# A change to a kernel

A Trainium2 kernel in Tile. Each change is traced through the code before it is run; then its result is given, and at the end why.

## The inputs

From the reference program:

~~~python
D_MODEL = 1024
BATCH = 1
SEQ = 1024
DEPTH = 2
N_MIXERS = 2
CONV_WIDTH = 31
HGRN_HEADS = 8
HGRN_DK = D_MODEL // HGRN_HEADS
HGRN_DV = D_MODEL // HGRN_HEADS
FORGET_DIM = HGRN_HEADS * HGRN_DK
CHUNK = 64
D_FF = 4 * D_MODEL
N_CONV_LAYERS = (DEPTH + 1) // 2
N_HGRN_LAYERS = DEPTH // 2
EPS = 1e-6
kernel_name = "hybrid_conformer_hgrn2_adaln_encoder"
_drawn_inputs = setup_inputs
def setup_inputs(seed: int = 0) -> dict:
    key = jax.random.key(seed)
    ks = jax.random.split(key, 20)
    f32 = jnp.float32
    D = D_MODEL
    def nrm(k, shape, scale):
        return jax.random.normal(k, shape, f32) * scale
    return {
        "x": nrm(ks[0], (BATCH, SEQ, D), 1.0),
        "c": nrm(ks[1], (BATCH, D), 1.0),
        "norm1_g": 1.0 + nrm(ks[2], (DEPTH, D), 0.05),
        "norm2_g": 1.0 + nrm(ks[3], (DEPTH, D), 0.05),
        "ada_w": nrm(ks[4], (DEPTH, D, 6 * D), 0.5 * D ** -0.5),
        "ada_b": nrm(ks[5], (DEPTH, 6 * D), 0.01),
        "mlp_w1": nrm(ks[6], (DEPTH, D, D_FF), D ** -0.5),
        "mlp_w2": nrm(ks[7], (DEPTH, D_FF, D), D_FF ** -0.5),
        "conv_w_in": nrm(ks[8], (N_CONV_LAYERS, D, 2 * D), D ** -0.5),
        "conv_dw_w": nrm(ks[9], (N_CONV_LAYERS, CONV_WIDTH, D), CONV_WIDTH ** -0.5),
        "conv_dw_b": nrm(ks[10], (N_CONV_LAYERS, D), 0.01),
        "conv_ln_g": 1.0 + nrm(ks[11], (N_CONV_LAYERS, D), 0.05),
        "conv_ln_b": nrm(ks[12], (N_CONV_LAYERS, D), 0.01),
        "conv_w_out": nrm(ks[13], (N_CONV_LAYERS, D, D), D ** -0.5),
        "hgrn_w_in": nrm(ks[14], (N_HGRN_LAYERS, D, 5 * D), D ** -0.5),
        "hgrn_lb_logits": nrm(ks[15], (DEPTH, FORGET_DIM), 0.5),
        "hgrn_gn_g": 1.0 + nrm(ks[16], (N_HGRN_LAYERS, D), 0.05),
        "hgrn_w_out": nrm(ks[17], (N_HGRN_LAYERS, D, D), D ** -0.5),
        "final_g": 1.0 + nrm(ks[18], (D,), 0.05),
    }
def setup_inputs(seed=0):
    import zlib
    import numpy as np
    out = dict(_drawn_inputs(seed))
    spreads = {}
    factors = {'norm1_g': 3.638,
     'conv_dw_b': 8.0,
     'conv_ln_g': 4.896,
     'conv_ln_b': 8.0,
     'hgrn_lb_logits': 6.935,
     'hgrn_gn_g': 6.413}
    for name, (base, spread) in spreads.items():
        noise = np.random.default_rng([zlib.crc32(name.encode()), seed]).standard_normal(out[name].shape)
        drawn = base * np.exp(spread * noise) if base else spread * noise
        out[name] = __import__('jax').numpy.asarray(drawn.astype(out[name].dtype))
    for name, factor in factors.items():
        out[name] = (out[name] * factor).astype(out[name].dtype)
    return out
~~~

## The kernel

This version passes the check below. Parts that the changes do not touch are left out, as marked.

~~~python
import itertools
import concourse.bass as bass
import numpy as np
from concourse import mybir
F32 = mybir.dt.float32
F32R = mybir.dt.float32r
U8 = mybir.dt.uint8
I32 = mybir.dt.int32
AF = mybir.ActivationFunctionType
ALU = mybir.AluOpType
P = 128
D = 1024
T = 1024
NB = D // P
H = 512
NH = 8
FF = 4 * D
FC = 4
NCHUNK = FF // P // FC
# ... lines 20 to 22 left out
UW = T // 2 + PAD
EPS = 1e-6
C = 128
NC = T // C
LEVELS = [1, 2, 4, 8, 16, 32, 64]
GATES = [[], [0], [], [1], [], [2], [], [3], [4, 5, 6, 7]]
QUOTA = [5] + [17] * 7 + [5, 10, 10, 10, 10, 10, 13]
NORM = 3
VSPLIT = 72
AT = [(1, 0, 8), (2, 0, 5), (2, 0, 6)]
# ... lines 33 to 41 stand in the diff
ADA_PE = [(0, 2)]
_VECS = [("c", 8), ("norm1_g", 16), ("norm2_g", 16), ("conv_dw_b", 8), ("conv_ln_g", 8), ("conv_ln_b", 8),
         ("hgrn_lb_logits", 16), ("hgrn_gn_g", 8), ("final_g", 8)]
VOFF = {}
_o = 0
for _n, _c in _VECS:
# ... lines 48 to 50 left out
class K:
    def __init__(self, tc, ins, out):
        self.tc, self.nc, self.ins, self.out = tc, tc.nc, ins, out
        self.uid = self.ndg = 0
        self.pin = self.pins = self.stay = False
        self.turn = {"acc": 0, "aux": 0}
        self.pq = self.kept = None
    def nm(self, s):
        self.uid += 1
        return f"{s}_{self.uid}"
    def t512(self, s="t"):
        return self.tp.tile([P, H], F32, tag="t", name=self.nm(s))
    def bank(self, tag):
        self.turn[tag] = (self.turn[tag] + 1) % 4
        pool = self.pq if self.pq is not None and self.turn[tag] == 3 else self.pp
        return pool.tile([P, H], F32, tag=tag, name=self.nm(tag))
    def acc(self):
        return self.bank("acc")
    def aux(self):
        return self.bank("aux")
# ... lines 71 to 148 stand in the diff
        for k in range(n):
            hi, lo = acts[k][:, 0], acts[k][:, 1]
            wh, wl = (t[:, cols] for t in w[k])
            if among and k in among:
                among[k]()
            m = self.nc.tensor.matmul(ps, wh, hi, start=(k == 0), stop=False)
            if among and k in among:
                self.tc.keep_in_program_order(m)
            self.nc.tensor.matmul(ps, wh, lo, start=False, stop=False)
            self.nc.tensor.matmul(ps, wl, hi, start=False, stop=(k == n - 1))
    def mm3_paced(self, ps, w, acts, swap=False):
        n = len(acts)
        for k in range(n):
            hi, lo = acts[k] if swap else (acts[k][:, 0], acts[k][:, 1])
            wh, wl = w[k]
            for i, (a, b) in enumerate(((wh, hi), (wh, lo), (wl, hi))):
                m = self.nc.tensor.matmul(ps, a, b, start=(k == 0 and i == 0), stop=(k == n - 1 and i == 2))
                if self.pin or self.pins and k + i == 0:
# ... lines 167 to 169 left out
    def split(self, dst, src, eng=None):
        self.nc.scalar.copy(out=dst[:, 0], in_=src)
        return (eng or self.nc.vector).tensor_tensor(out=dst[:, 1], in0=src, in1=dst[:, 0].bitcast(F32),
                                                     op=ALU.subtract)
    def setup(self):
# ... lines 175 to 187 left out
        self.mod = cp.tile([P, 2, 6, NB], F32, name="mod")
        self.AB = cp.tile([P, 2, 2, NB], F32, name="AB")
# ... lines 190 to 193 left out
    def V(self, name, layer=0):
# ... lines 195 to 204 left out
    def load_masks(self):
        nc = self.nc
        self.masks = self.cp.tile([P, len(LEVELS), P], U8, name="masks")
        st = self.ada_tile(2)[:, 0:len(LEVELS) * P]
        nc.sync.dma_start(out=st, in_=self.ins["masks"])
        nc.scalar.copy(out=self.masks.rearrange("p l t -> p (l t)"), in_=st)
    def lower_bounds(self):
        nc, cp = self.nc, self.cp
        l0, l1 = self.V("hgrn_lb_logits", 0), self.V("hgrn_lb_logits", 1)
        w = cp.tile([P, 5, NB], F32, name="lbw")
        e = w[:, 0:2]
        nc.vector.tensor_tensor(out=w[:, 2], in0=l0, in1=l1, op=ALU.max)
        nc.vector.tensor_tensor(out=w[:, 0], in0=l0, in1=w[:, 2], op=ALU.subtract)
        nc.vector.tensor_tensor(out=w[:, 1], in0=l1, in1=w[:, 2], op=ALU.subtract)
        nc.scalar.activation(out=e, in_=e, func=AF.Exp)
        nc.vector.tensor_tensor(out=w[:, 2], in0=w[:, 0], in1=w[:, 1], op=ALU.add)
        nc.vector.reciprocal(out=w[:, 2], in_=w[:, 2])
        nc.vector.tensor_tensor(out=w[:, 0], in0=w[:, 0], in1=w[:, 2], op=ALU.mult)
        nc.vector.tensor_tensor(out=w[:, 1], in0=w[:, 1], in1=w[:, 2], op=ALU.mult)
        nc.vector.tensor_tensor(out=w[:, 1], in0=w[:, 0], in1=w[:, 1], op=ALU.add)
        nc.vector.tensor_tensor(out=w[:, 3], in0=w[:, 1], in1=w[:, 0], op=ALU.subtract)
# ... lines 226 to 231 stand in the diff
    def cond_rows(self, bufs):
        nc = self.nc
        out = self.sp.tile([P, D], F32, tag="cond", name=self.nm("cond"), bufs=1) if bufs else self.ada_tile(bufs)
        if self.kept is not None:
            nc.sync.dma_start(out=out, in_=self.kept.broadcast_to([P, D]))
            return out
        self.kept = self.dp.tile([1, D], F32, name="kept")
        for s in range(2):
            c, v = (self.t512(t)[0:1] for t in ("c", "silu"))
            nc.sync.dma_start(out=c, in_=self.ins["c"][:, self.hs(s)])
            nc.scalar.activation(out=v, in_=c, func=AF.Sigmoid)
            nc.vector.tensor_tensor(out=v, in0=c, in1=v, op=ALU.mult)
            ps = self.aux()
            nc.tensor.matmul(ps, self.ones_m[0:1], v, start=True, stop=True)
            nc.scalar.copy(out=out[:, self.hs(s)], in_=ps)
        nc.sync.dma_start(out=self.kept, in_=out[0:1])
        return out
    def ada(self, layer, part, cond, tile, eng="vector", late=False):
        nc = self.nc
        for b in range(NB):
            if layer == part == 0 and b == NB - 1:
                eng = "vector"
            raw = tile()
# ... lines 255 to 277 left out
    def ada_pe(self, layer, part, steps):
        nc = self.nc
        w = self.ins["ada_w"].rearrange("(k p) n -> p k n", p=P)
        ps = [self.acc() for _ in range(2)]
        for k in range(NB):
            raw = self.hp.tile([P, D], F32, tag="h", name=self.nm("raw"))
# ... lines 284 to 291 left out
        rows = []
# ... lines 293 to 296 left out
        ps = self.aux()
        for b in range(NB):
            nc.tensor.matmul(ps[:, b:b + 1], rows[b], self.ones_c[0:1], start=True, stop=True)
        self.ada_done(layer, part, ps[:, 0:NB], 0, NB)
        yield
    def ada_done(self, layer, part, src, b, n, eng=None):
        nc = self.nc
        o = (layer * 6 + part) * NB + b
        m = self.mod[:, layer, part, b:b + n]
        eng = eng or nc.vector
        eng.tensor_tensor(out=m, in0=src, in1=self.adab[:, o:o + n], op=ALU.add)
        if part in (1, 4):
            g = self.V("norm1_g" if part == 1 else "norm2_g", layer)[:, b:b + n]
            ab = self.AB[:, layer, part // 4, b:b + n]
            if eng is nc.vector:
                eng.scalar_tensor_tensor(out=ab, in0=m, scalar=1.0, in1=g, op0=ALU.add, op1=ALU.mult)
            else:
                eng.tensor_tensor(out=ab, in0=m, in1=g, op=ALU.mult)
                eng.tensor_tensor(out=ab, in0=ab, in1=g, op=ALU.add)
    def adas(self, items, bufs):
# ... lines 317 to 322 stand in the diff
        nc = self.nc
        ri = r.bitcast(I32)
        nc.vector.tensor_scalar(out=ri, in0=v.bitcast(I32), scalar1=1, scalar2=None, op0=ALU.logical_shift_right)
        nc.vector.tensor_scalar(out=ri, in0=ri, scalar1=-1, scalar2=0x5f3759df, op0=ALU.mult, op1=ALU.add)
        for _ in range(3):
            nc.vector.tensor_tensor(out=q, in0=r, in1=r, op=ALU.mult)
            nc.vector.scalar_tensor_tensor(out=q, in0=v, scalar=-0.5, in1=q, op0=ALU.mult, op1=ALU.mult)
            nc.vector.scalar_tensor_tensor(out=r, in0=q, scalar=1.5, in1=r, op0=ALU.add, op1=ALU.mult)
    def newton(self, ps, n=4):
        w = self.rp.tile([P, 3, 8], F32, tag="r", name=self.nm("rw"))
        v, r, q = (w[:, i, 0:n] for i in range(3))
        self.nc.vector.tensor_scalar(out=v, in0=ps[:, 0:n], scalar1=EPS, scalar2=None, op0=ALU.add)
        self.newton_rsqrt(r, v, q)
        return r
    def spread(self, r):
        nc = self.nc
        n = r.shape[-1]
# ... lines 340 to 346 left out
    def token_sums(self, ps, sq, pin=False):
# ... lines 348 to 352 left out
    def sumsq(self, srcs, npool=0, late=False):
# ... lines 354 to 356 left out
        for i in sorted(range(len(srcs)), key=lambda i: (i % n, i)):
# ... lines 358 to 362 left out
            eng, acc = (nc.vector, a) if i < n else (nc.gpsimd, pa)
# ... lines 364 to 372 left out
    def hs(self, s):
        return s if isinstance(s, slice) else slice(s * H, (s + 1) * H)
    def stages(self, srcs, npool=0, ps=None):
        st = {}
        acc = None
        n = srcs[0].shape[-1]
        for i, x in enumerate(srcs):
            sq = self.qp.tile([P, H], F32, tag="sq", name=self.nm("sq"))[:, 0:n]
            self.nc.scalar.activation(out=sq, in_=x, func=AF.Square)
            if i:
                eng = self.nc.gpsimd if i < npool else self.nc.vector
                eng.tensor_tensor(out=acc, in0=acc, in1=sq, op=ALU.add)
            else:
                acc = sq
        def sums():
            st["ps"] = self.aux() if ps is None else ps
            self.token_sums(st["ps"], acc, True)
# ... lines 390 to 401 stand in the diff
    def mod_scale(self, layer, n, s, b, r):
        t = self.t512("h")
        i = self.nc.vector.scalar_tensor_tensor(out=t, in0=self.x[b][:, self.hs(s)],
                                                scalar=self.AB[:, layer, n, b:b + 1], in1=r, op0=ALU.mult, op1=ALU.mult)
        return t, i
    def mod_split(self, layer, n, b, t):
        shift = self.gcol(layer, 3 * n, b)
        h = self.hp.tile([P, 2, H], F32R, tag="h", name=self.nm("h"))
        self.nc.scalar.activation(out=h[:, 0], in_=t, func=AF.Identity, bias=shift)
        i = self.nc.vector.scalar_tensor_tensor(out=h[:, 1], in0=t, scalar=shift, in1=h[:, 0].bitcast(F32),
                                                op0=ALU.add, op1=ALU.subtract)
        return h, i
    def mod_split_pool(self, layer, n, s, b, r):
        nc = self.nc
        h = self.hp.tile([P, 2, H], F32R, tag="h", name=self.nm("h"))
        t = self.t512("h")
        nc.vector.scalar_tensor_tensor(out=t, in0=self.x[b][:, self.hs(s)], scalar=self.AB[:, layer, n, b:b + 1],
                                       in1=r, op0=ALU.mult, op1=ALU.mult)
        nc.scalar.activation(out=t, in_=t, func=AF.Identity, bias=self.gcol(layer, 3 * n, b))
        nc.scalar.copy(out=h[:, 0], in_=t)
        nc.gpsimd.tensor_tensor(out=h[:, 1], in0=t, in1=h[:, 0].bitcast(F32), op=ALU.subtract)
        return h
    def norm_mod(self, layer, n, s, r):
        ts, res = [], []
        for b in range(NB + 2):
            if b < NB:
                t, i = self.mod_scale(layer, n, s, b, r)
                ts.append(t)
                if b:
                    self.tc.keep_in_program_order(i)
            if b >= 2:
                h, i = self.mod_split(layer, n, b - 2, ts[b - 2])
# ... lines 434 to 439 stand in the diff
            if s:
                self.tc.keep_in_program_order(i)
    def start(self):
        nc = self.nc
        cond = self.cond_rows(AW)
        for s in range(2):
            self.load_x(s)
        ps = self.aux()
        for s in range(2):
            sums, _, _ = self.stages(self.xs(s), ps=ps[:, 4 * s:])
            sums()
        r = self.newton(ps, 8)
        rs = [self.spread(r[:, 4 * s:4 * s + 4]) for s in range(2)]
# ... lines 453 to 455 left out
        def block(b):
            for s in range(2):
                if s:
                    h[s].append(self.mod_split_pool(0, 0, s, b, rs[s]))
                else:
                    t, _ = self.mod_scale(0, 0, s, b, rs[s])
# ... lines 462 to 477 left out
    def conv_in(self, b, h):
        nc, sp = self.nc, self.sp
# ... lines 480 to 498 left out
    def conv_pe(self, b, u):
        nc, sp = self.nc, self.sp
        n0, n1, late = TAPS[b]
        banks = []
        for x, w, lo, hi, more in ((u[:, 2], self.dws[:, b], 0, n0, late), (u[:, 0], self.dw[:, b, 0::2], n1, NE, 0)):
# ... lines 504 to 513 left out
    def conv_taps(self, b, u, banks, mus, ada):
        nc, sp = self.nc, self.sp
# ... lines 516 to 529 left out
        for out, x, w, n, lo, hi in ((g, u[:, 1], wo, H + 1, 0, NE - 1), (pp, u[:, 2], ws, H, n0, NE)):
# ... lines 531 to 542 left out
        bias = self.V("conv_dw_b")[:, b:b + 1]
# ... lines 544 to 558 left out
        nc.scalar.copy(out=m, in_=mu)
# ... lines 560 to 567 left out
        ps = self.aux()
# ... lines 569 to 575 left out
        for _ in ada or ():
            pass
        return r
    def conv_swish(self, ys, r, s):
        nc = self.nc
        z, ts = [], []
        pin = lambda i: self.tc.keep_in_program_order(i) if not s else None
        def scale(b):
            i = nc.vector.scalar_tensor_tensor(out=ys[b], in0=ys[b], scalar=self.V("conv_ln_g")[:, b:b + 1], in1=r,
                                               op0=ALU.mult, op1=ALU.mult)
            if b:
                pin(i)
            t = self.t512("sg")
            nc.scalar.activation(out=t, in_=ys[b], func=AF.Sigmoid, bias=self.V("conv_ln_b")[:, b:b + 1])
            ts.append(t)
# ... lines 591 to 593 left out
        def split(b):
            z.append(self.hp.tile([P, 2, H], F32R, tag="h", name=self.nm("z")))
            i = self.split(z[b], ts[b], nc.gpsimd if s else None)
            pin(i)
        for b in range(NB + 2):
            for n, f in enumerate((scale, swish, split)):
# ... lines 600 to 602 left out
    def conv_layer(self, h):
        nc, tc = self.nc, self.tc
        with tc.tile_pool(name="y", bufs=2 * NB) as self.yp:
            Y = [[], []]
            with tc.tile_pool(name="conv", bufs=3) as self.sp:
                u = None
                for u in self.conv_in(0, h):
                    pass
                mus = [self.mu.tile([P, H], F32, tag="mu", name=self.nm("mu")) for _ in range(2)]
                for b in range(NB):
# ... lines 613 to 619 stand in the diff
                    for ys, y in zip(Y, self.conv_taps(b, u, ac, mus, sc2 if b == NB - 1 else None)):
                        ys.append(y)
                    u = un
                self.conv_center(Y[0], mus[0], 0)
                next(sc2)
            with tc.tile_pool(name="convout", bufs=6) as self.sp:
# ... lines 626 to 632 stand in the diff
                tile = lambda: self.ada_tile(0)
                g4 = self.ada(0, 4, cond, tile, "gpsimd")
                z = [self.conv_swish(Y[0], r, 0)]
                r = self.conv_rms(Y[1], late=True)
                self.out_proj("co", z, 0, 0, step=lambda: next(g4, None))
                self.stay = False
                z.append(self.conv_swish(Y[1], r, 1))
                for _ in self.ada(0, 3, self.cond_rows(0), tile, "gpsimd"):
# ... lines 641 to 669 stand in the diff
            n = slice(s.start - half * H, s.stop - half * H) if isinstance(s, slice) else slice(0, H)
            acts = [ring[ch * FC + k, half][:, :, n] for k in range(FC)]
            for m in range(2):
# ... lines 673 to 688 stand in the diff
        for i, (done, part) in enumerate(zip(parts, parts[1:])):
            sums, spread, st = self.stages(self.xs(done))
            sk = SK[layer + i]
            for q in range(4):
                group(NCHUNK - 1, q, part, 3, {sk[0][1]: {sk[0][2]: sums}} if q == sk[0][0] else
                      {sk[1][1]: {sk[1][2]: spread}} if q == sk[1][0] else {})
                if q == sk[1][0]:
                    mid(done, st["r"])
    def hgrn_in(self, hd, h, out, among={}):
        nc = self.nc
        sp = self.sp
        col = slice(hd, hd + 1)
        def proj(part, s):
            ps = self.acc()
            w = self.weights(("hi", hd, part))
            for i, _ in enumerate(self.mm3_paced(ps, w, h[s])):
                f = among.get((part, s, i))
# ... lines 706 to 711 left out
        KK = [sp.tile([P, T], F32, tag="k4", name=self.nm("K"), bufs=5) for _ in range(2)]
# ... lines 713 to 739 left out
        out.update(F=F, KK=KK, QQ=QQ, q=q, ks=ks)
# ... lines 741 to 760 left out
    def scan(self, hd, e):
        nc, sp = self.nc, self.sp
        F, KK, QQ, q, ks, V = (e[n] for n in ("F", "KK", "QQ", "q", "ks", "V"))
        V = V[hd % 2]
# ... lines 765 to 773 left out
        A, B = KK
        dec = [(F[0], 0), (F[1], 0)]
        for li, c in enumerate(LEVELS):
# ... lines 777 to 791 left out
            N = sp.tile([P, T], F32, tag="k4", name=self.nm("K"), bufs=5)
# ... lines 793 to 804 left out
            A = N
# ... lines 806 to 821 left out
            else:
                src = lambda j: self.view(dec[0][0], dec[0][1] + j, [[2 * nb, 2], [2, nb]])
# ... lines 824 to 837 left out
        def states(d, grp, kt):
            S = (Sf, Sb)[d]
            at = lambda n: S[:, n % 4] if d == 0 else S[:, n]
# ... lines 841 to 852 left out
        def output(g):
            ps = self.aux()
            for j in range(4):
                n = 4 * g + j
                cs = slice(n * C, (n + 1) * C)
                o = ps[:, j * C:(j + 1) * C]
                mm = [(ST[:, cs], V[:, n])]
                if n > 0:
                    mm.append((QQ[:, 1, cs], Sf[:, n % 4]))
                if n < NC - 1:
                    mm.append((QQ[:, 0, cs], Sb[:, n]))
                for i, (a, b) in enumerate(mm):
                    nc.tensor.matmul(o, a, b, start=(i == 0), stop=(i == len(mm) - 1))
            out = self.O[hd][:, self.hs(g)]
            nc.scalar.copy(out=out, in_=ps)
            for j in range(4):
                c = slice(j * C, (j + 1) * C)
                nc.scalar.activation(out=ps[:, c], in_=out[:, c], func=AF.Square,
                                     accum_out=var[:, 4 * g + j:4 * g + j + 1])
            v = var[:, 4 * g:4 * g + 4]
            nc.vector.tensor_scalar(out=v, in0=v, scalar1=1.0 / P, scalar2=EPS, op0=ALU.mult, op1=ALU.add)
# ... lines 874 to 894 left out
        w = self.rp.tile([P, 2, NC], F32, tag="hw", name=self.nm("hw"), bufs=2)
# ... lines 896 to 907 left out
    def gate(self, hd, h):
        nc = self.nc
        w = self.weights(("hi", hd, 4))
        for s in range(2):
# ... lines 912 to 915 left out
            first = (hd, s) not in self.begun
# ... lines 917 to 931 left out
        for i, _ in enumerate(scan):
# ... lines 933 to 935 left out
    def hgrn_layer(self, h):
# ... lines 937 to 941 left out
        for hd in range(NH + 1):
            e = {}
            if hd < NH:
                self.M.append(self.xp.tile([P, T], F32, tag="x", name=self.nm("m")))
            if hd:
                self.O.append(self.M[hd] if hd < NH else
                              self.sp.tile([P, T], F32, tag="e4", name=self.nm("o"), bufs=3))
# ... lines 949 to 979 left out
    def finish(self, s, r=None, npool=NB):
        nc = self.nc
        if r is None:
            sums, spread, st = self.stages(self.xs(s))
# ... lines 984 to 987 left out
        xs = self.xs(s)
# ... lines 989 to 1000 left out
    def build(self):
        tc, nc = self.tc, self.nc
        self.plan()
        with tc.tile_pool(name="cp", bufs=1) as self.cp, tc.tile_pool(name="xp", bufs=NB) as self.xp, \
                tc.tile_pool(name="hp", bufs=2 * NB) as self.hp, tc.tile_pool(name="wp", bufs=3) as self.wp, \
                tc.tile_pool(name="tp", bufs=5) as self.tp, tc.tile_pool(name="rp", bufs=4) as self.rp, \
                tc.tile_pool(name="dp", bufs=1, space=bass.MemoryType.DRAM) as self.dp:
            self.x = [self.xp.tile([P, T], F32, tag="x", name=self.nm("x")) for _ in range(NB)]
            with tc.tile_pool(name="pp", bufs=3, space=bass.MemoryType.PSUM) as self.pp:
                self.squares(True)
                with tc.tile_pool(name="mu", bufs=2, space=bass.MemoryType.PSUM) as self.mu:
                    with tc.tile_pool(name="start", bufs=AW) as self.sp:
# ... lines 1013 to 1016 left out
                with tc.tile_pool(name="pq", bufs=1, space=bass.MemoryType.PSUM) as self.pq:
                    self.rest(z)
    def squares(self, on):
        if on:
            self.qpool = self.tc.tile_pool(name="sq", bufs=3)
            self.qp = self.qpool.__enter__()
        else:
# ... lines 1024 to 1041 stand in the diff
            assert next(gen, None) is None
        self.squares(False)
        self.part2(h2)
    def part2(self, h2):
        tc, nc = self.tc, self.nc
        spill = [self.dp.tile([P, T], F32, name=f"spill{b}") for b in range(NB)]
        for b in range(NB):
            nc.sync.dma_start(out=spill[b], in_=self.x[b])
        with tc.tile_pool(name="hgrn", bufs=2) as self.sp:
            z = self.hgrn_layer(h2)
        self.squares(True)
# ... lines 1053 to 1063 stand in the diff
def _arrays(inputs):
    a = {n: np.ascontiguousarray(inputs[n]) for n in _INS}
    cols = lambda v: np.ascontiguousarray(np.asarray(v).reshape(-1, P).T)
    a["x"] = np.ascontiguousarray(np.asarray(inputs["x"]).reshape(T, D).T)
    a["c"] = np.asarray(inputs["c"]).reshape(1, D)
    a["vecs"] = np.concatenate([cols(inputs[n]) for n, _ in _VECS], axis=1)
# ... lines 1070 to 1075 left out
    s, t = np.arange(P)[:, None], np.arange(P)[None, :]
    x = s ^ t
    a["masks"] = np.concatenate([((x >= c) & (x < 2 * c)).astype(np.float32) for c in LEVELS], axis=1)
    a["ident"] = np.eye(P, dtype=np.float32)
    return a
def kernel(**inputs):
# ... lines 1082 to 1088 stand in the diff
    out = nc.dram_tensor("out", (D, T), F32, kind="ExternalOutput").ap()
    with _tile.TileContext(nc, schedule_with_timeline_sim=True) as tc:
        K(tc, aps, out).build()
    r = _run(nc, [{f"in_{n}": a for n, a in arrays.items()}], core_ids=[0])
    return np.ascontiguousarray(r.results[0]["out"].T).reshape(1, T, D)
~~~

## The check

Each version is built for the chip and then run in the instruction-level simulator with its race detector on. The run must end, and the outputs must be finite and agree with the reference within bounds. A version can fail by a data race, a semaphore race, a deadlock, NaN or inf, wrong values, a read of memory that it has not written, or a refusal by the build. The simulator fills memory that was never written with NaN and refuses most reads of bytes that still belong to an earlier tile. Tile gives a tile its slot at its first write; tiles of one tag take their slots in the order in which the code first writes them, while other ready work may be reordered; a deadlock over slots is found when the kernel is built.

## Change 1, to the kernel above

~~~diff
--- before.py
+++ after.py
@@ -33,9 +33,13 @@
 TAPS = [(2, 16, 0)] * 6 + [(3, 16, 5), (16, 13, 0)]
 CPOOL = (5, 6, 7)
 OA = [(0, 4), (1, 2), (1, 3)]
-OB = [(0, 3), (1, 2), (1, 3)]
+OB = [(0, 1, 3), (1, 1, 2), (1, 1, 3)]
 SK = [[(0, 1, 2), (2, 0, 0)], [(1, 1, 0), (3, 1, 0)], [(1, 0, 0), (3, 0, 0)]]
+NPAIR = FF // P // 2
+KH = NB // 2
+ORDER = [1, 2, 5, 6, 3, 7, 4]
 EARLY = 2
+KEEP = 3
 QT = 256
 AW = 12
 PW = [("ci", 0, 0), ("ci", 0, 1), ("co", 3), ("co", 4)]
@@ -71,78 +75,121 @@
     def plan(self):
         i = self.ins
         L = []
-        col = lambda w, n: w[:, n * P:(n + 1) * P].rearrange("(k p) n -> p k n", p=P)
-        w_in, w_out = i["conv_w_in"][0], i["conv_w_out"][0]
+        rows = lambda w: w.rearrange("(k p) n -> p k n", p=P)
+        col = lambda w, n: rows(w[:, n * P:(n + 1) * P])
+        w_in = i["conv_w_in"][0]
+        def out(key, w):
+            for b in range(NB):
+                L.append(((key, b), [col(w, b)], "std" if b >= NB - KEEP else "spill"))
+            for b in range(NB - KEEP - 1, -1, -1):
+                L.append(((key, b, "again"), [], "again"))
         for b in range(NB):
-            L.append((("ci", b, 0), col(w_in, b)))
-            L.append((("ci", b, 1), col(w_in, NB + b)))
-        for b in range(NB):
-            L.append((("co", b), col(w_out, b)))
+            L.append((("ci", b, 0), [col(w_in, b)], "std"))
+            L.append((("ci", b, 1), [col(w_in, NB + b)], "std"))
+        out("co", i["conv_w_out"][0])
         for l in range(2):
             if l == 1:
                 hw = i["hgrn_w_in"][0]
                 for h in range(NH + 1):
                     for part in (1, 2, 0):
                         if h < NH:
-                            L.append((("hi", h, part), col(hw, part * NB + h)))
+                            L.append((("hi", h, part), [col(hw, part * NB + h)], "std"))
                     for k in range(2 if h < NH and h % 2 == 0 else 0):
                         c = 3 * D + h * P
-                        L.append((("hv", h, k), hw[k * H:(k + 1) * H, c:c + 2 * P].rearrange("(k p) n -> p k n", p=P)))
+                        L.append((("hv", h, k), [rows(hw[k * H:(k + 1) * H, c:c + 2 * P])], "std"))
                     for g in GATES[h]:
-                        L.append((("hi", g, 4), col(hw, 4 * NB + g)))
-                for b in range(NB):
-                    L.append((("ho", b), col(i["hgrn_w_out"][0], b)))
+                        L.append((("hi", g, 4), [col(hw, 4 * NB + g)], "std"))
+                out("ho", i["hgrn_w_out"][0])
             w1, w2 = i["mlp_w1"][l], i["mlp_w2"][l]
-            def second(ch):
+            for p in range(NPAIR):
+                c = slice(2 * p * P, (2 * p + 2) * P)
+                L.append((("w1", l, p), [rows(w1[k * KH * P:(k + 1) * KH * P, c]) for k in range(2)], "pair"))
+            for ch in range(NCHUNK):
                 for q in range(4):
-                    L.append((("w2", l, ch, q),
-                              w2[ch * FC * P:(ch + 1) * FC * P, q * 256:(q + 1) * 256].rearrange(
-                                  "(k p) n -> p k n", p=P)))
-            for ob in range(NCHUNK * FC):
-                L.append((("w1", l, ob), col(w1, ob)))
-                if ob % FC == 0 and ob > 0:
-                    second(ob // FC - 1)
-            second(NCHUNK - 1)
+                    L.append((("w2", l, ch, q), [rows(w2[ch * FC * P:(ch + 1) * FC * P, q * 256:(q + 1) * 256])],
+                              "std"))
         self.wlist = L
-        self.extra = {("ho", b): ("sp", "a", 1) for b in range(3, NB)}
-        self.extra.update({("w2", l, NCHUNK - 1, 3): ("sp", "a", 1) for l in range(2)})
-        self.extra.update({("co", b): ("sp", "a", 1) if b < 6 else ("yp", "y", 2) for b in range(3, NB)})
-        self.wnext = 0
-        self.raws = []
+        self.windex = {e[0]: j for j, e in enumerate(L)}
+        self.extra = {("co", b): ("sp", "a") for b in (3, 4)}
+        self.extra.update({("w2", l, NCHUNK - 1, 3): ("sp", "a") for l in range(2)})
+        self.wnext = self.fnext = 0
+        self.raws = {}
         self.wready = {}
+        self.wdram = {}
+    def raw(self):
+        return self.wp.tile([P, 1024], F32, tag="raw", name=self.nm("raw"), bufs=4)
     def fetch(self, upto):
-        while self.wnext + len(self.raws) <= min(upto, len(self.wlist) - 1):
-            ap = self.wlist[self.wnext + len(self.raws)][1]
-            raw = self.wp.tile([P, 1024], F32, tag="raw", name=self.nm("raw"), bufs=2)
-            self.nc.sync.dma_start(out=raw.rearrange("p (k n) -> p k n", n=ap.shape[-1]), in_=ap)
-            self.raws.append(raw)
+        while self.fnext <= min(upto, len(self.wlist) - 1):
+            key, aps, _ = self.wlist[self.fnext]
+            self.raws[key] = []
+            for ap in aps:
+                raw = self.raw()
+                self.nc.sync.dma_start(out=raw.rearrange("p (k n) -> p k n", n=ap.shape[-1]), in_=ap)
+                self.raws[key].append(raw)
+            self.fnext += 1
     def prep(self, upto):
-        nc = self.nc
         while self.wnext <= min(upto, len(self.wlist) - 1):
             self.fetch(self.wnext)
-            key, ap = self.wlist[self.wnext]
-            raw = self.raws.pop(0)
-            n = ap.shape[-1]
-            pool, tag, m = self.extra.get(key, ("wp", None, 1))
-            pool = getattr(self, pool)
-            parts = []
-            for i in range(m):
-                c = slice(i * 1024 // m, (i + 1) * 1024 // m)
-                wh, wl = (pool.tile([P, 1024 // m], F32R, tag=tag or t, name=self.nm(t)) for t in ("wh", "wl"))
-                i = nc.scalar.copy(out=wh, in_=raw[:, c])
-                if self.stay:
-                    self.tc.keep_in_program_order(i)
-                eng = nc.gpsimd if key in PW else nc.vector
-                i = eng.tensor_tensor(out=wl, in0=raw[:, c], in1=wh.bitcast(F32), op=ALU.subtract)
-                if self.stay and eng is nc.gpsimd:
-                    self.tc.keep_in_program_order(i)
-                parts += [(wh[:, k * n:(k + 1) * n], wl[:, k * n:(k + 1) * n]) for k in range(1024 // m // n)]
-            self.wready[key] = parts
+            key, aps, kind = self.wlist[self.wnext]
+            raws = self.raws.pop(key)
+            self.wready[key] = {"std": self.prep_std, "spill": self.prep_std, "again": self.prep_again,
+                                "pair": self.prep_pair}[kind](key, aps, raws, kind)
             self.wnext += 1
+    def wtiles(self, key):
+        pool, tag = self.extra.get(key, ("wp", "w"))
+        bufs = {} if key in self.extra else {"bufs": 6}
+        return [getattr(self, pool).tile([P, 1024], F32R, tag=tag, name=self.nm(t), **bufs) for t in ("wh", "wl")]
+    def prep_std(self, key, aps, raws, kind):
+        nc = self.nc
+        raw = raws[0]
+        n = aps[0].shape[-1]
+        wh, wl = self.wtiles(key)
+        i = nc.scalar.copy(out=wh, in_=raw)
+        if self.stay:
+            self.tc.keep_in_program_order(i)
+        eng = nc.gpsimd if key in PW else nc.vector
+        i = eng.tensor_tensor(out=wl, in0=raw, in1=wh.bitcast(F32), op=ALU.subtract)
+        if self.stay and eng is nc.gpsimd:
+            self.tc.keep_in_program_order(i)
+        if kind == "spill":
+            self.wdram[key] = [self.dp.tile([P, 1024], F32, tag=t, name=t) for t in (self.nm("wd"), self.nm("wd"))]
+            for d, w in zip(self.wdram[key], (wh, wl)):
+                nc.sync.dma_start(out=d, in_=w.bitcast(F32))
+        return [(wh[:, k * n:(k + 1) * n], wl[:, k * n:(k + 1) * n]) for k in range(1024 // n)]
+    def prep_again(self, key, aps, raws, kind):
+        w = self.wtiles(key)
+        for t, d in zip(w, self.wdram[key[:2]]):
+            self.nc.sync.dma_start(out=t.bitcast(F32), in_=d)
+        return [tuple(t[:, k * P:(k + 1) * P] for t in w) for k in range(NB)]
+    def prep_pair(self, key, aps, raws, kind):
+        nc = self.nc
+        r1, r2 = (r.rearrange("p (k n) -> p k n", n=2 * P) for r in raws)
+        a11, a21, a12, a22 = (r[:, :, j * P:(j + 1) * P] for r in (r1, r2) for j in range(2))
+        s1 = self.wp.tile([P, KH, P], F32, tag="s1", name=self.nm("s1"), bufs=1)
+        ops = {}
+        def split(i, a):
+            w = self.wp.tile([P, 2, KH * P], F32R, tag="w", name=self.nm("wp"), bufs=6)
+            hi, lo = (w[:, j].rearrange("p (k n) -> p k n", n=P) for j in range(2))
+            nc.scalar.copy(out=hi, in_=a)
+            nc.vector.tensor_tensor(out=lo, in0=a, in1=hi.bitcast(F32), op=ALU.subtract)
+            ops[i] = w
+        def add(out, a, b, op=ALU.subtract):
+            nc.gpsimd.tensor_tensor(out=out, in0=a, in1=b, op=op)
+        split(1, a11)
+        split(2, a12)
+        add(s1, a21, a22, ALU.add)
+        add(a21, a11, a21)
+        split(5, s1)
+        add(a11, s1, a11)
+        split(6, a11)
+        add(a12, a12, a11)
+        split(3, a12)
+        split(7, a21)
+        split(4, a22)
+        return ops
     def weights(self, key, ahead=2):
-        i = next(j for j, (k, _) in enumerate(self.wlist) if k == key)
         if ahead:
-            self.prep(i + ahead)
+            self.prep(self.windex[key] + ahead)
         return self.wready[key]
     def mm3(self, ps, w, cols, acts, among=None):
         n = len(acts)
@@ -226,6 +273,8 @@
         nc.vector.tensor_scalar(out=w[:, 4], in0=w[:, 3], scalar1=-1.0, scalar2=1.0, op0=ALU.mult, op1=ALU.add)
         self.lb, self.lbc = w[:, 3], w[:, 4]
     def ada_tile(self, bufs):
+        if bufs == "raw":
+            return self.raw()
         if bufs:
             return self.sp.tile([P, D], F32, tag="aw", name=self.nm("aw"), bufs=bufs)
         return self.hp.tile([P, D], F32, tag="h", name=self.nm("aw"))
@@ -317,6 +366,7 @@
         cond = self.cond_rows(bufs)
         for layer, part in items:
             yield from self.ada(layer, part, cond, lambda: self.ada_tile(bufs), "gpsimd", True)
+        yield
     def gcol(self, layer, part, b):
         return self.mod[:, layer, part, b:b + 1]
     def newton_rsqrt(self, r, v, q):
@@ -390,12 +440,11 @@
         def spread():
             st["r"] = self.spread(self.newton(st["ps"], n // P))
         return sums, spread, st
-    def norm_among(self, layer, n, s, h, at):
-        sums, spread, st = self.stages(self.xs(s))
-        h.append(None)
+    def norm_among(self, layer, s, B, at):
+        sums, spread, st = self.stages(self.xs(s)[::-1] if s else self.xs(s))
         out = {}
-        for (b, k), f in zip(at, (sums, spread, lambda: h.__setitem__(s, self.norm_mod(layer, n, s, st["r"])))):
-            out.setdefault(b, {})[k] = f
+        for (*b, k), f in zip(at, (sums, spread, lambda: self.mlp_norm(layer, s, st["r"], B))):
+            out.setdefault(tuple(b), {})[k] = f
         return out
     def xs(self, s):
         return [self.x[b][:, self.hs(s)] for b in range(NB)]
@@ -434,6 +483,65 @@
                 self.tc.keep_in_program_order(i)
                 res.append(h)
         return res
+    def pieces(self, pool, tag, bufs):
+        t = [pool.tile([P, 2, H], F32, tag=tag, name=self.nm("ts"), bufs=bufs) for _ in range(KH // 2)]
+        return [t[k // 2][:, k % 2] for k in range(KH)]
+    def mlp_norm(self, layer, s, r, B):
+        nc, sp = self.nc, self.sp
+        pin = self.tc.keep_in_program_order
+        shift = self.mod[:, layer, 3]
+        sh1, sh2 = ([shift[:, j * KH + k:j * KH + k + 1] for k in range(KH)] for j in range(2))
+        def scale(j, dst):
+            for k in range(KH):
+                b = j * KH + k
+                i = nc.vector.scalar_tensor_tensor(out=dst[k], in0=self.x[b][:, self.hs(s)],
+                                                   scalar=self.AB[:, layer, 1, b:b + 1], in1=r,
+                                                   op0=ALU.mult, op1=ALU.mult)
+                if b:
+                    pin(i)
+            return dst
+        def split(src, shifts, pool, tag, bufs=None):
+            res = []
+            more = {"bufs": bufs} if bufs else {}
+            for k in range(KH):
+                h = pool.tile([P, 2, H], F32R, tag=tag, name=self.nm("h"), **more)
+                hi = h[:, 0].bitcast(F32)
+                if shifts is None:
+                    nc.scalar.copy(out=h[:, 0], in_=src[k])
+                    i = nc.vector.tensor_tensor(out=h[:, 1], in0=src[k], in1=hi, op=ALU.subtract)
+                else:
+                    nc.scalar.activation(out=h[:, 0], in_=src[k], func=AF.Identity, bias=shifts[k])
+                    i = nc.vector.scalar_tensor_tensor(out=h[:, 1], in0=src[k], scalar=shifts[k], in1=hi,
+                                                       op0=ALU.add, op1=ALU.subtract)
+                pin(i)
+                res.append(h)
+            return res
+        if s == 0:
+            t21 = [sp.tile([P, H], F32, tag="c", name=self.nm("ts"), bufs=KH) for _ in range(KH)]
+            self.t11 = scale(0, self.pieces(sp, "hx", 12))
+            B[1] = split(self.t11, sh1, self.hp, "h")
+            self.t21 = scale(1, t21)
+            B[2] = split(self.t21, sh2, self.hp, "h")
+            return
+        d = self.rp.tile([P, KH], F32, tag="dsh", name=self.nm("dsh"), bufs=1)
+        nc.vector.tensor_tensor(out=d, in0=shift[:, KH:], in1=shift[:, 0:KH], op=ALU.subtract)
+        t11, t21 = self.t11, self.t21
+        def sub(out, a, b, eng=nc.vector):
+            for k in range(KH):
+                i = eng.tensor_tensor(out=out[k], in0=a[k], in1=b[k], op=ALU.subtract)
+                if eng is nc.vector:
+                    pin(i)
+        t12 = scale(0, self.pieces(sp, "hx", 12))
+        sub(t11, t12, t11)
+        B[5] = split(t11, None, self.hp, "h")
+        t22 = scale(1, self.pieces(sp, "hx", 12))
+        sub(t11, t22, t11)
+        B[6] = split(t11, sh2, self.hp, "h")
+        sub(t12, t22, t12, nc.gpsimd)
+        B[3] = split(t22, sh2, sp, "hx", 12)
+        sub(t21, t21, t11, nc.gpsimd)
+        B[7] = split(t12, [d[:, k:k + 1] for k in range(KH)], sp, "hx", 12)
+        B[4] = split(t21, None, sp, "hx", 12)
     def load_x(self, s):
         for b in range(NB):
             i = self.nc.sync.dma_start(out=self.x[b][:, self.hs(s)], in_=self.ins["x"][b * P:(b + 1) * P, self.hs(s)])
@@ -613,7 +721,7 @@
                     nxt = self.conv_in(b + 1, h) if b + 1 < NB else iter(())
                     un = next(nxt, None)
                     if b == NB - 1:
-                        self.prep(next(i for i, (k, _) in enumerate(self.wlist) if k[0] == "co") + 2)
+                        self.prep(self.windex["co", 0] + 2)
                         sc2 = self.ada_pe(0, 2, (0, 1, 6))
                     ac = self.conv_pe(b, u)
                     next(nxt, None)
@@ -626,7 +734,7 @@
                 def mid():
                     self.conv_center(Y[1], mus[1], 1)
                     self.stay = True
-                    self.prep(next(i for i, (k, _) in enumerate(self.wlist) if k[0] == "co") + 4)
+                    self.prep(self.windex["co", 0] + 4)
                 r = self.conv_rms(Y[0], sc2, mid)
                 self.load_x(1)
                 cond = self.cond_rows(0)
@@ -641,29 +749,79 @@
                     pass
         return z
     def out_proj(self, key, z, layer, s, step=lambda: None, among={}):
-        for b in range(NB):
-            w = self.weights((key, b), 3 if s == 0 else 0)
+        for n in range(NB):
+            b = NB - 1 - n if s else n
+            w = self.weights((key, b, "again") if s and n >= KEEP else (key, b), 0 if s and n < KEEP else 3)
             ps = self.acc()
-            self.mm3(ps, w, slice(0, P), z[s], among.get(b))
+            self.mm3(ps, w, slice(0, P), z[s], among.get((n,)))
             self.residual(ps, layer, 2, b, s)
             step()
-    def mlp(self, layer, h, mid=None, step=lambda: None, among={}):
+    def hidden(self, layer, B, step=lambda: None, among={}):
+        nc = self.nc
+        A = [self.dp.tile([P, T], F32, tag=t, name=t) for t in (self.nm("hid") for _ in range(2 * NPAIR))]
+        st = {}
+        def evict(ps):
+            e = self.t512("e")
+            nc.scalar.copy(out=e, in_=ps)
+            return e
+        def put(o, s, ps, e):
+            c = self.sp.tile([P, H], F32, tag="c", name=self.nm("c"), bufs=KH)
+            nc.vector.tensor_tensor(out=c, in0=ps, in1=e, op=ALU.add)
+            nc.vector.scalar_tensor_tensor(out=c, in0=c, scalar=0.0, in1=c, op0=ALU.max, op1=ALU.mult)
+            nc.sync.dma_start(out=A[o][:, self.hs(s)], in_=c)
+        def product(p, i):
+            W = self.weights(("w1", layer, p), 1)
+            d = st.setdefault(p, {})
+            if i in (1, 5):
+                d["bank", i] = self.acc()
+            elif i in (2, 4):
+                d["bank", i] = self.aux()
+            ps = d["bank", {6: 1, 7: 1, 3: 5}.get(i, i)]
+            f = among.get((p, i), {})
+            for k in range(KH):
+                wh, wl = (W[i][:, j, k * P:(k + 1) * P] for j in range(2))
+                hi, lo = B[i][k][:, 0], B[i][k][:, 1]
+                if k in f:
+                    f[k]()
+                m = nc.tensor.matmul(ps, wh, hi, start=(k == 0 and i not in (3, 6, 7)), stop=False,
+                                     skip_group_check=True)
+                if k in f:
+                    self.tc.keep_in_program_order(m)
+                nc.tensor.matmul(ps, wh, lo, start=False, stop=False, skip_group_check=True)
+                nc.tensor.matmul(ps, wl, hi, start=False, stop=(k == KH - 1), skip_group_check=True)
+            o = 2 * p
+            if i in (1, 5, 6, 7):
+                d["e", i] = evict(ps)
+            if i == 2:
+                put(o, 0, ps, d["e", 1])
+            elif i == 3:
+                put(o, 1, ps, d["e", 6])
+            elif i == 7:
+                put(o + 1, 1, ps, d["e", 5])
+            elif i == 4:
+                put(o + 1, 0, ps, d["e", 7])
+                step()
+        for p in range(EARLY):
+            for i in ORDER[:2]:
+                product(p, i)
+        for i in ORDER[2:]:
+            for p in range(EARLY):
+                product(p, i)
+        for p in range(EARLY, NPAIR):
+            for i in ORDER:
+                product(p, i)
+        return A
+    def output(self, layer, A, mid, step=lambda: None):
         nc = self.nc
         ring = {}
-        def first(ob, halves=(0, 1)):
-            w = self.weights(("w1", layer, ob))
-            for s in halves:
-                ps = self.acc()
-                self.mm3(ps, w, slice(0, P), h[s], None if s else among.get(ob))
-                r = self.t512("r")
-                nc.scalar.activation(out=r, in_=ps, func=AF.Relu)
-                a = self.sp.tile([P, 2, H], F32R, tag="a", name=self.nm("a"))
-                nc.scalar.activation(out=a[:, 0], in_=r, func=AF.Square)
-                nc.vector.scalar_tensor_tensor(out=r, in0=ps, scalar=0.0, in1=r, op0=ALU.max, op1=ALU.mult)
-                nc.vector.tensor_tensor(out=a[:, 1], in0=r, in1=a[:, 0].bitcast(F32), op=ALU.subtract)
-                ring[ob, s] = a
-            if s:
-                step()
+        def load(ob):
+            a = self.raw() if ob < FC else self.sp.tile([P, T], F32, tag="ar", name=self.nm("ar"), bufs=2)
+            nc.sync.dma_start(out=a, in_=A[ob])
+            for s in range(2):
+                pool, tag = (self.hp, "h") if ob < FC else (self.sp, "a")
+                t = pool.tile([P, 2, H], F32R, tag=tag, name=self.nm("a"))
+                self.split(t, a[:, self.hs(s)])
+                ring[ob, s] = t
         def group(ch, q, s, ahead=2, among={}):
             w = self.weights(("w2", layer, ch, q), ahead)
             half = s.start // H if isinstance(s, slice) else s
@@ -673,16 +831,14 @@
                 ps = self.acc()[:, 0:n.stop - n.start]
                 self.mm3(ps, w, slice(m * P, (m + 1) * P), acts, among.get(m))
                 self.residual(ps, layer, 5, 2 * q + m, s)
-        for s in range(2):
-            for ob in range(EARLY):
-                first(ob, (s,))
-        for ob in range(EARLY, NCHUNK * FC):
-            first(ob)
-            if ob % FC == 0 and ob > 0:
-                for q in range(4):
-                    for s in range(2):
-                        group(ob // FC - 1, q, s)
-                    step()
+        for ob in range(FC):
+            load(ob)
+        for ch in range(NCHUNK - 1):
+            for q in range(4):
+                load((ch + 1) * FC + q)
+                for s in range(2):
+                    group(ch, q, s)
+                step()
         parts = [0, 1] if layer == 0 else [0, slice(H, H + QT), slice(H + QT, T)]
         for q in range(4):
             group(NCHUNK - 1, q, parts[0], 3)
@@ -1024,18 +1180,20 @@
             self.qpool.__exit__(None, None, None)
     def rest(self, z):
         tc, nc = self.tc, self.nc
+        B = {}
+        with tc.tile_pool(name="hidden0", bufs=1) as self.sp:
+            self.lower_bounds()
+            gen = self.adas([(0, 5)], "raw")
+            self.out_proj("co", z, 0, 1, among=self.norm_among(0, 0, B, OA))
+            A = self.hidden(0, B, lambda: next(gen, None), self.norm_among(0, 1, B, OB))
         with tc.tile_pool(name="mlp0", bufs=10) as self.sp:
-            self.lower_bounds()
-            h, h2 = [], []
-            gen = self.adas([(0, 5), (1, 1), (1, 0), (1, 2), (1, 4), (1, 3), (1, 5)], 2)
-            self.out_proj("co", z, 0, 1, among=self.norm_among(0, 1, 0, h, OA))
-            m = self.norm_among(0, 1, 1, h, OB)
-            calls = itertools.count()
+            gen = self.adas([(1, 1), (1, 0), (1, 2), (1, 4), (1, 3), (1, 5)], 2)
+            h2 = []
+            self.load_masks()
             def step():
-                for _ in range(2 if next(calls) < FC else 1):
+                for _ in range(2):
                     next(gen, None)
-            self.load_masks()
-            self.mlp(0, h, mid=lambda s, r: h2.append(self.norm_mod(1, 0, s, r)), step=step, among=m)
+            self.output(0, A, lambda s, r: h2.append(self.norm_mod(1, 0, s, r)), step)
             *self.last, st = self.stages(self.xs(1), 5)
             h2.append(None)
             self.late = lambda: h2.__setitem__(1, self.norm_mod(1, 0, 1, st["r"]))
@@ -1053,11 +1211,13 @@
         self.x = [self.xp.tile([P, T], F32, tag="x", name=self.nm("x")) for _ in range(NB)]
         for b in range(NB):
             nc.sync.dma_start(out=self.x[b], in_=spill[b])
+        B = {}
+        with tc.tile_pool(name="hidden1", bufs=1) as self.sp:
+            self.out_proj("ho", z, 1, 0)
+            self.out_proj("ho", z, 1, 1, among=self.norm_among(1, 0, B, OA))
+            A = self.hidden(1, B, among=self.norm_among(1, 1, B, OB))
         with tc.tile_pool(name="mlp1", bufs=10) as self.sp:
-            h = []
-            self.out_proj("ho", z, 1, 0)
-            self.out_proj("ho", z, 1, 1, among=self.norm_among(1, 1, 0, h, OA))
-            self.mlp(1, h, mid=self.finish, among=self.norm_among(1, 1, 1, h, OB))
+            self.output(1, A, self.finish)
             self.finish(slice(H + QT, T), npool=3)
         self.squares(False)
 _INS = ["mlp_w1", "mlp_w2", "conv_w_in", "conv_w_out", "hgrn_w_in", "hgrn_w_out"]
@@ -1082,7 +1242,7 @@
     import concourse.bacc as _bacc
     import concourse.tile as _tile
     from concourse.bass_utils import run_bass_kernel_spmd as _run
-    nc = _bacc.Bacc("TRN2", target_bir_lowering=False, num_devices=1)
+    nc = _bacc.Bacc("TRN2", target_bir_lowering=False, num_devices=1, dynamic_dma_scratch_size=1024)
     arrays = _arrays(inputs)
     aps = {n: nc.dram_tensor(f"in_{n}", a.shape, mybir.dt.from_np(a.dtype), kind="ExternalInput").ap()
            for n, a in arrays.items()}
~~~

### Trace

1. Hunks in order.
- Constants: `OB` keyed by (pair, product, k); `NPAIR`=16, `KH`=4, `ORDER`, `KEEP`=3.
- `plan`/`prep`: one tag "w" (6 × 4 KiB) replaces "wh"/"wl", "raw" goes 2→4, DRAM spill with "again" reload, paired W1 with seven combinations, `s1` (2 KiB).
- `ada_tile("raw")`; a trailing `yield` in `adas`.
- `norm_among` calls `mlp_norm`; tags "hx" (12 × 4 KiB), "c" (4 × 2 KiB), "dsh".
- `prep` uses `windex`; `out_proj` reverses blocks for s=1.
- `mlp` becomes `hidden` (DRAM results `A`) and `output` (reload; tags "ar", "a", "h").
- `rest`/`part2`: pools hidden0/hidden1 before mlp0/mlp1.
- `dynamic_dma_scratch_size=1024`.

2. Weight algebra. `a11, a21, a12, a22` come from r1 j=0, r1 j=1, r2 j=0, r2 j=1, so the first index is the output block and the second the contraction half. `s1`=a21+a22=S1. `add(a21, a11, a21)` gives S3=a11−a21. `add(a11, s1, a11)` gives S2=S1−a11, after `split(1, a11)` has read a11. `add(a12, a12, a11)` gives S4=a12−S2, after `split(2, a12)`. Tile tracks these in-place hazards on raw. GpSimd sees only SBUF. These are Winograd's left factors.

3. Activation algebra. Unshifted t's are used: t11 becomes t12−t11 (T1, shift cancels, `shifts=None`), then t22−T1=T2 (shift sh2). t12 becomes t22−t12=T3, with shift `d`=sh2−sh1. t21 becomes t21−T2, where both shifts are sh2, so none remains. B4 is therefore −T4, and C21 should add it. B5's split reads t11 before the second overwrite. Correct.

4. Products. Bank 1: P1, then P6 (U2), then P7 (U3). Bank 5: P5, then P3.
- put i=2: P2+e1=C11.
- i=3: P5+P3+e6=C12.
- i=7: U3+e5=C22.
- i=4: P4+e7=U3+a22(b21−T2)=C21.

`start` is false for 3, 6, 7, so bits set by P1/P5 remain and the matmuls add. The Trainium skill states that `last_mm` has no effect and that a synchronised mid-group read is allowed. Each bank is private to its group, so no other `first_mm` clears it. `put` has one PSUM operand, and its second operation is max(c,0)·c, the squared ReLU. Both halves of A[2p], A[2p+1] are written.

5. Does "w" deadlock? A pair makes 7 tiles for 6 slots, in order 1,2,5,6,3,7,4. p0 fills six; p0-4 takes the slot of p0-1, p1-1 that of p0-2, p1-2 that of p1-1 or of p0-5, whichever is freed first. In code, P2(1) precedes P5(0). P5(0) needs B5, whose `mlp_norm` is emitted within product(1,1) at k=3, and p0's weight 5; it does not need P2(1). It is ready work and may be scheduled past P2(1). Then p1-5, p1-6, p1-3 and p1-7 each take a slot that an earlier product has freed. P6(0) waits for e1(0), B6 and p0's weight 6. No cycle by data.

6. "c" slots: the four t21 tiles occupy all four. `put(0,0,…)` from product(0,2) precedes in code the `mlp_norm` that frees them. Does that `mlp_norm` need the put? It needs x[s=1], r and t11, not c. The blocked put holds one aux bank and e1(0). `sums`, P2(0), any aux use of `spread` and P2(1) fit four aux banks; the t tag has 5. So t21 gets freed after B4 and the put goes on.

7. Could the pins close that loop? If `keep_in_program_order` put a Vector instruction behind every earlier one, the pinned scales would wait for the stuck put. The body is unseen. The passing code bears on it: at old product `ob`=1, `weights` emits ob 3's Vector split, which needs ob 0's slot, released only by `first(0,(1,))`, which needs `h[1]` from the pinned `norm_mod` emitted later. An all-earlier meaning would have deadlocked there. The new chain also starts unpinned (`if b: pin(i)` skips b=0), and no put or weight split lies inside it. This closes.

8. "hx": t11, t12, t22 take 2 each (6); B3 takes 4 (10); B7 needs 2 beyond 12. By then t22's last reader is B3 or the t12 subtract, and t11's last reader is the GpSimd t21 subtract, all before B7. After B7, t12 is free too: B3+B7+B4=12 exactly. In "h", z[1]=8 and B1+B2=8 make 16; B5 and B6 follow z[1]'s release.

9. "t" and acc: e5(0), e5(1), e6(0), e6(1) plus at most one more live. Closes.

10. Spill and reload: co0..4 are stored from `wh`,`wl` as F32, and again 4..0 is read by `self.wdram[key[:2]]`, written earlier. co5..7 hold all six w slots until s=1 n=0..2, which call `weights(..., 0)` on entries already ready; "again" 4 follows co7's release. co3/4 sit in convout's "a" and are not used after that pool closes. The pinned `copy` of co5 waits for co0's matmul, emitted earlier. Bitcasting to F32 keeps both DMA dtypes equal; the Trainium skill says a float32r destination counts as a cast, which is SWDGE-only, so the bitcast avoids it on the sync queue. Whether the build objects to F32-typed DMA bytes feeding F32R matmuls is not shown; a small residual risk.

11. `output`: ch 0's ring is 8 "h" tiles; ob 4..7 take 8 "a" slots, ob 8 two more. ob 9 waits until group(1,3) ends; those groups need only ob 4..7. At the end 8 + 2 (w2 7,3) = 10. `load` reads A[ob] after both half stores through a tracked DRAM tile.

12. Steps: `output` makes 28 steps of two, 56 calls, for six parts. At 8 or 9 yields per part plus the trailing one, 49 or 55 yields end within 56, so the later assert holds; the yield lines are left out. (0,5) gets 16 calls in `hidden`, before `residual(..., 5, ...)`.

13. Space in hidden0, KiB: x 32, h 64, w 24, raw 16, s1 2, t 10, sq 6 = 154; hx 48, c 8, cond 4 = 60; total 214. mlp0: a 40, ar 8, aw 8, cond 4 = 60, also 214. With 224−1=223, about 9 remain for cp and rp. The printed constant tiles are small: masks 896 B, mod 384, AB 128, lbw 160, vectors about 384. In bytes 219136 of 228352, leaving 9216; cp cannot be summed fully as lines are left out. Other phases gain 10 KiB in wp against 15 KiB freed. The reduced scratch serves the SWDGE rings; every printed DMA is on sync.

14. Forecast. No printed line yields wrong values, an unordered access or a cycle. The riskiest access is the "c" tile of the first `put` behind t21; it closes because `mlp_norm`'s chain starts unpinned and needs no put. Unseen constant tiles and the F32R reload are the remaining doubts. The version is expected to pass.

Verdict before the run: it passes the check (chance of passing: 72 in 100).

### Result

The version passed the check. It also gave the right result on a Trainium2 chip.

## Why change 1 passed

A near version deadlocked:

~~~text
DeadlockException: Deadlock detected!
Tile wh_1190_7722 (needed by I-7724, InstTensorCopy from kernel.py::146) is waiting for a slot of tag 'w' of pool 'wp' (bufs=6); all of that tag's slots are held by wh_1170_7584, wh_1180_7654, wh_1187_7716, wl_1171_7585, wl_1181_7655, wl_1188_7717.
Tile raw_1264_8147 (needed by I-8148, InstDMACopy from kernel.py::126) is waiting for a slot of tag 'raw' of pool 'wp' (bufs=4); all of that tag's slots are held by raw_1189_7720, raw_1194_7754, raw_1199_7788, raw_1204_7822.
Tile acc_1226_7977 (needed by I-7978, InstMatmult from kernel.py::200) is waiting for a slot of tag 'acc' of pool 'pq' (bufs=1); all of that tag's slots are held by acc_1218_7893.
[cut]
~~~

From that version to this one:

~~~diff
--- before.py
+++ after.py
@@ -112,4 +112,5 @@
         self.windex = {e[0]: j for j, e in enumerate(L)}
         self.extra = {("co", b): ("sp", "a") for b in (3, 4)}
+        self.extra.update({("w2", l, NCHUNK - 1, 3): ("sp", "a") for l in range(2)})
         self.wnext = self.fnext = 0
         self.raws = {}
@@ -441,5 +442,5 @@
         return sums, spread, st
     def norm_among(self, layer, s, B, at):
-        sums, spread, st = self.stages(self.xs(s))
+        sums, spread, st = self.stages(self.xs(s)[::-1] if s else self.xs(s))
         out = {}
         for (*b, k), f in zip(at, (sums, spread, lambda: self.mlp_norm(layer, s, st["r"], B))):
@@ -815,5 +816,5 @@
         ring = {}
         def load(ob):
-            a = self.sp.tile([P, T], F32, tag="ar", name=self.nm("ar"), bufs=2)
+            a = self.raw() if ob < FC else self.sp.tile([P, T], F32, tag="ar", name=self.nm("ar"), bufs=2)
             nc.sync.dma_start(out=a, in_=A[ob])
             for s in range(2):
~~~

The place that could most easily have broken is the last chunk of `output`. `group(NCHUNK - 1, q, parts[0], 3)` runs over all four q for the first part, and the later loop over `zip(parts, parts[1:])` uses the same four weights again. So four hi/lo pairs, 8 tiles, stay live, and tag "w" has `{"bufs": 6}`. The line that keeps this right is `self.extra.update({("w2", l, NCHUNK - 1, 3): ("sp", "a") for l in range(2)})`. It puts the fourth pair in "a", where 8 ring tiles and 2 weights make exactly 10.

The near version lacks that line; its other two differences, the order of `xs` and the tag of the first four loads, touch no tile of "w". Its message shows wh_1190_7722 waiting at the std split while three wh and three wl tiles hold all six slots of "w". By the code's name order these are the pairs for q = 0, 1, 2. They are released only after the second part's groups, while the first part's q = 3 needs the waiting tile. The second part likely cannot finish first: `SK[0]` runs `sums` inside its q = 0 group, before a pinned matmul, and `sums` needs the x blocks that the first part's q = 3 updates. The acc wait fits this: by name order acc_1218_7893, which holds the slot, is that group's second accumulator. The raw wait follows likewise: raw_1189_7720 feeds the blocked split, with later raws behind it.

The rule comes from the message and the code. The old kernel had 3 "wh" and 3 "wl" slots and the same protection, its `("sp", "a", 1)` entry.

The trace in hindsight. The step nearest the cause is 11, whose count of 8 + 2 = 10 in "a" includes the pair for (7, 3). It uses that pair only as a load on "a". It never counts the four pairs of the last chunk against the 6 slots of "w", which is what the near version's run turns on. Step 14 names the "c" tile as the riskiest access instead.

Step 7 rests on the left-out body of `keep_in_program_order`, step 12 on left-out yields, and step 13 on left-out constant tiles. The pass settles the three for this build, and with them the build's acceptance of the F32R reload in step 10. The chip run agreed with the reference.

To carry over. When separate weight tags are merged into one with a fixed number of slots, count the weights kept live across a loop that is run again for a second part, and check that any surplus pair is still routed to another pool with room for it.
